# Initial load of x split by column halves rather than by token tiles, with one semaphore per half for the transposes

A Trainium2 kernel in raw Bass, reviewed for correctness before it was run.

## The reference

~~~python
import jax, jax.numpy as jnp
from jax import lax
import numpy as np
D_MODEL = 2048
BATCH = 1
SEQ = 256
DEPTH = 1
HEAD_DIM = 128
EPS = 1e-6
GDN_HEADS = 8
GDN_WIDTH = GDN_HEADS * HEAD_DIM
GDN_CONV = 4
GDN_CHUNK = 64
SWA_GROUPS = ((128, 1), (512, 4), (2048, 16))
SWA_HEADS_PER_GROUP = 4
SWA_HEADS = SWA_HEADS_PER_GROUP * len(SWA_GROUPS)
SWA_WIDTH = SWA_HEADS * HEAD_DIM
SWA_OUT_WIDTH = SWA_HEADS_PER_GROUP * HEAD_DIM
SWA_BLOCK = 128
ROPE_THETA = 10000.0
NEG_INF = -1e30
D_FF = 4 * D_MODEL
IN_SIZES = (3 * GDN_WIDTH, GDN_WIDTH, GDN_HEADS, GDN_HEADS, 3 * SWA_WIDTH, D_MODEL, D_MODEL)
IN_COLS = sum(IN_SIZES)
kernel_name = "hybrid_gdn_dilated_swa_block"
def _rmsnorm(x, w):
    x32 = x.astype(jnp.float32)
    y = x32 * lax.rsqrt(jnp.mean(jnp.square(x32), axis=-1, keepdims=True) + EPS)
    return (y * w.astype(jnp.float32)).astype(x.dtype)
def _l2norm(x):
    x32 = x.astype(jnp.float32)
    return x32 * lax.rsqrt(jnp.sum(jnp.square(x32), axis=-1, keepdims=True) + EPS)
def _split_cols(t):
    points, acc = [], 0
    for sz in IN_SIZES[:-1]:
        acc += sz
        points.append(acc)
    return jnp.split(t, points, axis=-1)
def _causal_conv(x, w):
    c = x.shape[-1]
    return lax.conv_general_dilated(
        x, w[:, None, :].astype(x.dtype), window_strides=(1,),
        padding=((GDN_CONV - 1, 0),), dimension_numbers=("NWC", "WIO", "NWC"),
        feature_group_count=c)
def _rope(x, positions):
    half = HEAD_DIM // 2
    inv_freq = ROPE_THETA ** (-jnp.arange(half, dtype=jnp.float32) / half)
    ang = positions.astype(jnp.float32)[..., None] * inv_freq
    cos = jnp.concatenate([jnp.cos(ang), jnp.cos(ang)], -1)[:, :, None, :]
    sin = jnp.concatenate([jnp.sin(ang), jnp.sin(ang)], -1)[:, :, None, :]
    x32 = x.astype(jnp.float32)
    rot = jnp.concatenate([-x32[..., half:], x32[..., :half]], -1)
    return (x32 * cos + rot * sin).astype(x.dtype)
def _gdn_chunked(q, k, v, g, beta):
    b, s, h, d = q.shape
    n = s // GDN_CHUNK
    def chunks(t):
        t = t.reshape((b, n, GDN_CHUNK, h) + t.shape[3:])
        return jnp.moveaxis(t, 3, 1)
    q, k, v, g, beta = (chunks(t) for t in (q, k, v, g, beta))
    G = jnp.cumsum(g, axis=-1)
    idx = jnp.arange(GDN_CHUNK)
    incl = idx[:, None] >= idx[None, :]
    strict = idx[:, None] > idx[None, :]
    diff = G[..., :, None] - G[..., None, :]
    decay = jnp.where(incl, jnp.exp(jnp.where(incl, diff, 0.0)), 0.0)
    k_beta = k * beta[..., None]
    a_kk = jnp.where(strict, jnp.einsum("bhnid,bhnjd->bhnij", k_beta, k) * decay, 0.0)
    eye = jnp.eye(GDN_CHUNK, dtype=q.dtype)
    rhs = jnp.concatenate([v * beta[..., None], k_beta * jnp.exp(G)[..., None]], axis=-1)
    sol = lax.linalg.triangular_solve(eye + a_kk, rhs, left_side=True, lower=True,
                                      unit_diagonal=True)
    u, w = sol[..., :d], sol[..., d:]
    a_qk = jnp.where(incl, jnp.einsum("bhnid,bhnjd->bhnij", q, k) * decay, 0.0)
    q_dec = q * jnp.exp(G)[..., None]
    g_last = G[..., -1]
    k_dec = k * jnp.exp(g_last[..., None] - G)[..., None]
    def step(state, inp):
        u_c, w_c, qd_c, aqk_c, kd_c, gl_c = inp
        v_new = u_c - jnp.einsum("bhcd,bhde->bhce", w_c, state)
        o_c = (jnp.einsum("bhcd,bhde->bhce", qd_c, state)
               + jnp.einsum("bhij,bhje->bhie", aqk_c, v_new))
        state = (state * jnp.exp(gl_c)[..., None, None]
                 + jnp.einsum("bhcd,bhce->bhde", kd_c, v_new))
        return state, o_c
    xs = tuple(jnp.moveaxis(t, 2, 0) for t in (u, w, q_dec, a_qk, k_dec, g_last))
    state0 = jnp.zeros((b, h, d, v.shape[-1]), q.dtype)
    _, o = lax.scan(step, state0, xs)
    o = jnp.moveaxis(o, 0, 2)
    return jnp.moveaxis(o, 1, 3).reshape(b, s, h, -1)
def _gdn_branch(qkv, z, a, bta, conv_w, a_log, dt_bias, norm_w):
    b, s, _ = qkv.shape
    qkv = jax.nn.silu(_causal_conv(qkv, conv_w))
    q, k, v = jnp.split(qkv, 3, axis=-1)
    q = _l2norm(q.reshape(b, s, GDN_HEADS, HEAD_DIM)) * (HEAD_DIM ** -0.5)
    k = _l2norm(k.reshape(b, s, GDN_HEADS, HEAD_DIM))
    v = v.reshape(b, s, GDN_HEADS, HEAD_DIM).astype(jnp.float32)
    beta = jax.nn.sigmoid(bta.astype(jnp.float32))
    g = -jnp.exp(a_log.astype(jnp.float32)) * jax.nn.softplus(
        a.astype(jnp.float32) + dt_bias.astype(jnp.float32))
    o = _gdn_chunked(q, k, v, g, beta)
    o = o * lax.rsqrt(jnp.mean(jnp.square(o), axis=-1, keepdims=True) + EPS)
    zh = z.reshape(b, s, GDN_HEADS, HEAD_DIM).astype(jnp.float32)
    o = o * norm_w.astype(jnp.float32) * jax.nn.silu(zh)
    return o.reshape(b, s, GDN_WIDTH).astype(qkv.dtype)
def _dilated_window_attention(q, k, v, n_back, dil):
    b, s, h, dh = q.shape
    L = s // dil
    nb = -(-L // SWA_BLOCK)
    Lp = nb * SWA_BLOCK
    def by_residue(t):
        t = t.reshape(b, L, dil, h, dh).transpose(0, 2, 1, 3, 4)
        t = jnp.pad(t, ((0, 0), (0, 0), (0, Lp - L), (0, 0), (0, 0)))
        return t.reshape(b, dil, nb, SWA_BLOCK, h, dh)
    def with_prev(t):
        prev = jnp.pad(t, ((0, 0), (0, 0), (1, 0), (0, 0), (0, 0), (0, 0)))[:, :, :-1]
        return jnp.concatenate([prev, t], axis=3)
    qb = by_residue(q)
    kk = with_prev(by_residue(k))
    vv = with_prev(by_residue(v))
    qi = jnp.arange(SWA_BLOCK)[:, None] + SWA_BLOCK
    kj = jnp.arange(2 * SWA_BLOCK)[None, :]
    dist = qi - kj
    blk = jnp.arange(nb)[:, None, None]
    valid = (dist >= 0) & (dist <= n_back) & ((blk - 1) * SWA_BLOCK + kj >= 0)
    scores = jnp.einsum("bdnqhc,bdnkhc->bdnhqk", qb, kk).astype(jnp.float32) * (HEAD_DIM ** -0.5)
    scores = jnp.where(valid[:, None], scores, NEG_INF)
    lse = jax.nn.logsumexp(scores, axis=-1)
    p = jnp.exp(scores - lse[..., None])
    o = jnp.einsum("bdnhqk,bdnkhc->bdnqhc", p.astype(v.dtype), vv)
    o = o.reshape(b, dil, Lp, h, dh)[:, :, :L].transpose(0, 2, 1, 3, 4).reshape(b, s, h, dh)
    lse = lse.transpose(0, 1, 2, 4, 3).reshape(b, dil, Lp, h)[:, :, :L]
    lse = lse.transpose(0, 2, 1, 3).reshape(b, s, h)
    return o, lse
def _swa_branch(qkv, positions, q_norm_w, k_norm_w):
    b, s, _ = qkv.shape
    q, k, v = jnp.split(qkv, 3, axis=-1)
    q = _rope(_rmsnorm(q.reshape(b, s, SWA_HEADS, HEAD_DIM), q_norm_w), positions)
    k = _rope(_rmsnorm(k.reshape(b, s, SWA_HEADS, HEAD_DIM), k_norm_w), positions)
    v = v.reshape(b, s, SWA_HEADS, HEAD_DIM)
    outs, lses = [], []
    for gi, (window, dil) in enumerate(SWA_GROUPS):
        hs = slice(gi * SWA_HEADS_PER_GROUP, (gi + 1) * SWA_HEADS_PER_GROUP)
        o, lse = _dilated_window_attention(q[:, :, hs], k[:, :, hs], v[:, :, hs], window // dil, dil)
        outs.append(o.astype(jnp.float32))
        lses.append(lse)
    wts = jax.nn.softmax(jnp.stack(lses), axis=0)
    o = jnp.sum(jnp.stack(outs) * wts[..., None], axis=0)
    return o.reshape(b, s, SWA_OUT_WIDTH).astype(qkv.dtype)
def setup_inputs(seed: int = 0) -> dict:
    key = jax.random.key(seed)
    ks = jax.random.split(key, 18)
    f32 = jnp.float32
    x = jax.random.normal(ks[0], (BATCH, SEQ, D_MODEL), f32)
    positions = jnp.broadcast_to(jnp.arange(SEQ, dtype=jnp.int32)[None, :], (BATCH, SEQ))
    ln1_w = 1.0 + 0.02 * jax.random.normal(ks[1], (DEPTH, D_MODEL), f32)
    w_in = jax.random.normal(ks[2], (DEPTH, D_MODEL, IN_COLS), f32) * D_MODEL ** -0.5
    gdn_conv_w = jax.random.normal(ks[3], (DEPTH, GDN_CONV, 3 * GDN_WIDTH), f32) * 0.5
    gdn_a_log = jnp.log(jax.random.uniform(ks[4], (DEPTH, GDN_HEADS), f32, 1.0, 16.0))
    dt = jnp.exp(jax.random.uniform(ks[5], (DEPTH, GDN_HEADS), f32, np.log(1e-3), np.log(1e-1)))
    gdn_dt_bias = dt + jnp.log(-jnp.expm1(-dt))
    gdn_norm_w = 1.0 + 0.02 * jax.random.normal(ks[6], (DEPTH, HEAD_DIM), f32)
    w_gdn_proj = jax.random.normal(ks[7], (DEPTH, GDN_WIDTH, D_MODEL), f32) * GDN_WIDTH ** -0.5
    swa_q_norm_w = 1.0 + 0.02 * jax.random.normal(ks[8], (DEPTH, HEAD_DIM), f32)
    swa_k_norm_w = 1.0 + 0.02 * jax.random.normal(ks[9], (DEPTH, HEAD_DIM), f32)
    w_swa_proj = jax.random.normal(ks[10], (DEPTH, SWA_OUT_WIDTH, D_MODEL), f32) * SWA_OUT_WIDTH ** -0.5
    w_out = jax.random.normal(ks[11], (DEPTH, D_MODEL, D_MODEL), f32) * D_MODEL ** -0.5
    ln2_w = 1.0 + 0.02 * jax.random.normal(ks[12], (DEPTH, D_MODEL), f32)
    w_ff1 = jax.random.normal(ks[13], (DEPTH, D_MODEL, D_FF), f32) * D_MODEL ** -0.5
    w_ff2 = jax.random.normal(ks[14], (DEPTH, D_FF, D_MODEL), f32) * D_FF ** -0.5
    return {"x": x, "positions": positions, "ln1_w": ln1_w, "w_in": w_in,
            "gdn_conv_w": gdn_conv_w, "gdn_a_log": gdn_a_log, "gdn_dt_bias": gdn_dt_bias,
            "gdn_norm_w": gdn_norm_w, "w_gdn_proj": w_gdn_proj,
            "swa_q_norm_w": swa_q_norm_w, "swa_k_norm_w": swa_k_norm_w,
            "w_swa_proj": w_swa_proj, "w_out": w_out, "ln2_w": ln2_w,
            "w_ff1": w_ff1, "w_ff2": w_ff2}
def reference(x, positions, ln1_w, w_in, gdn_conv_w, gdn_a_log, gdn_dt_bias, gdn_norm_w,
              w_gdn_proj, swa_q_norm_w, swa_k_norm_w, w_swa_proj, w_out, ln2_w, w_ff1, w_ff2):
    for l in range(DEPTH):
        h = _rmsnorm(x, ln1_w[l])
        proj = jnp.einsum("bsd,de->bse", h, w_in[l])
        gdn_qkv, gdn_z, gdn_a, gdn_b, swa_qkv, gate_a, gate_b = _split_cols(proj)
        o_a = _gdn_branch(gdn_qkv, gdn_z, gdn_a, gdn_b, gdn_conv_w[l], gdn_a_log[l],
                          gdn_dt_bias[l], gdn_norm_w[l])
        o_b = _swa_branch(swa_qkv, positions, swa_q_norm_w[l], swa_k_norm_w[l])
        y_a = jnp.einsum("bse,ed->bsd", o_a, w_gdn_proj[l])
        y_b = jnp.einsum("bse,ed->bsd", o_b, w_swa_proj[l])
        mixed = jax.nn.sigmoid(gate_a) * y_a + jax.nn.sigmoid(gate_b) * y_b
        x = x + jnp.einsum("bsd,de->bse", mixed, w_out[l])
        h = _rmsnorm(x, ln2_w[l])
        u = jax.nn.relu(jnp.einsum("bsd,df->bsf", h, w_ff1[l]))
        x = x + jnp.einsum("bsf,fd->bsd", jnp.square(u), w_ff2[l])
    return x
_drawn_inputs = setup_inputs
def setup_inputs(seed=0):
    import zlib
    import numpy as np
    out = dict(_drawn_inputs(seed))
    spreads = {}
    factors = {'ln1_w': 4.594,
     'gdn_norm_w': 8.0,
     'swa_q_norm_w': 8.0,
     'swa_k_norm_w': 8.0,
     'ln2_w': 13.141}
    for name, (base, spread) in spreads.items():
        noise = np.random.default_rng([zlib.crc32(name.encode()), seed]).standard_normal(out[name].shape)
        drawn = base * np.exp(spread * noise) if base else spread * noise
        out[name] = __import__('jax').numpy.asarray(drawn.astype(out[name].dtype))
    for name, factor in factors.items():
        out[name] = (out[name] * factor).astype(out[name].dtype)
    return out
~~~

## The kernel before

This version passed the check below.

Parts that the change does not touch are left out, as marked.

~~~python
import math
from contextlib import ExitStack
import concourse.bass as bass
import numpy as np
from concourse import mybir
F32 = mybir.dt.float32
F32R = mybir.dt.float32r
I32 = mybir.dt.int32
ALU = mybir.AluOpType
ACT = mybir.ActivationFunctionType
AX_X = mybir.AxisListType.X
P = 128
TT = 2
D = 2048
KC = D // P
N = 512
EPS = 1e-6
HG = 8
GW = HG * P
CONV = 4
DILS = (1, 4, 16)
NG = len(DILS)
HS = 4
WINDOW = 128
SW = NG * HS * P
FF = 4 * D
SCALE = P ** -0.5
NEG = -1e30
SIG_MIN = -44.0
TWO_PI_PARTS = (6.28125, 0.0019350051879882812, 3.0199159819e-07)
COL_GDN = 0
COL_Z = 3 * GW
COL_AB = COL_Z + GW
COL_SWA = COL_AB + 2 * HG
COL_GA = COL_SWA + 3 * SW
COL_GB = COL_GA + D
BASE = 1152
RAW = 4
PIECES = 4
FIRST_SPLITS = {3: (0, 1), 7: (2,), 11: (3,)}
LEVELS = 6
EVENTS = """x_ready w_rows w_bcast w_head pos_ready w_ab ident_made ones_made tri_made res_made swa_mask_made
    gdn_mask_made pad_made rows_turned cols_made res_product res_mask x_turned x_split_hi x_split_lo
    x_square sincos table ab_hi ab_split a_sq a_ss a_ln a_rs a_t1 a_t2 a_t12 a_newton a_roped a_turned a_stored
    ab_done g_sums g_exps b_turned b_xc b_conv b_clamp b_sig b_silu b_sq b_ss b_nl b_rn b_out b_z w_q
    w_scores w_masked w_max w_nm w_exp w_pturned w_pt w_pv w_rs w_o n_load n_rg n_rb n_kv n_rows n_rk
    n_kd n_rv n_diff n_min n_decay n_kk n_lt0 n_LT n_aq0 n_aq n_Ls n_P n_Pc n_TU n_T n_U n_u n_w n_vn
    n_wT n_S n_o0 n_Sc n_ws n_qs n_vn1 n_qe n_o1 n_oc n_sq n_nss n_nl n_nr n_on n_out d_turned d_hi d_lo
    m_mixed x_back e_turned e_hi e_lo e_square u_squared u_turned u_hi u_lo stored c_gate angles ab_act
    ab_vec g_vec n_init""".split()
def build_block(nc, x, positions, inv_freq, ln1_w, w_in, conv_w, a_log, dt_bias, gdn_norm_w, w_gdn_proj,
                q_norm_w, k_norm_w, w_swa_proj, w_out, ln2_w, w_ff1, w_ff2, out):
    ctx = ExitStack()
    with ctx:
        KB = 1024
        def sb(name, shape, dt, at):
            return nc.alloc_sbuf_tensor_at(name, shape, dt, offset=int(at * KB) + BASE)
        raw = sb("raw", [P, RAW, 4, N], F32, 0)
        hi = sb("hi", [P, PIECES, 2, N], F32R, 32)
        lo = sb("lo", [P, PIECES, 2, N], F32R, 48)
        st_hi = sb("st_hi", [P, KC, TT * P], F32R, 64)
        st_lo = sb("st_lo", [P, KC, TT * P], F32R, 80)
        ident = sb("ident", [P, P], F32, 96)
        ones = sb("ones", [P, P], F32, 96.5)
        tri = sb("tri", [P, P], F32, 97)
        lncol = sb("lncol", [P, 2 * KC], F32, 97.5)
        convcol = sb("convcol", [P, CONV * 3 * HG], F32, 97.75)
        gnw = sb("gnw", [P, P], F32, 98.25)
        small = sb("small", [P, 256], F32, 98.75)
        ab_s = sb("ab_s", [P, TT, 2 * HG], F32, 99.75)
        gdn_qkv = sb("gdn_qkv", [P, 3, HG, TT * P], F32, 100)
        zs = sb("zs", [P, TT, HG, P], F32, 124)
        swa_mask = sb("swa_mask", [P, NG, 2, P], F32, 132)
        o_b = sb("o_b", [P, TT, HS * P], F32, 140)
        swa_qk = sb("swa_qk", [P, 2, NG * HS, TT * P], F32, 144)
        swa_v = sb("swa_v", [P, TT, SW], F32, 168)
        x_tok = sb("x_tok", [P, TT, D], F32, 100)
        x_scr = sb("x_scr", [P, D], F32, 116)
        rows = sb("rows", [P, 2, P], F32, 124)
        bc = sb("bc", [P, 2, P], F32, 125)
        ab_raw = sb("ab_raw", [P, KC, 2 * HG], F32, 126)
        ab_whi = sb("ab_whi", [P, KC, 2 * HG], F32R, 127)
        ab_wlo = sb("ab_wlo", [P, KC, 2 * HG], F32R, 128)
        pos_i = sb("pos_i", [P, TT], I32, 129)
        arg = sb("arg", [P, 2, TT, P // 2], F32, 129.25)
        turns = sb("turns", [P, 2, TT, P // 2], F32, 130.25)
        invf = sb("invf", [P, P // 2], F32, 131.25)
        res_ind = sb("res_ind", [16, NG, P], F32, 200.5)
        xs = sb("xs", [P, TT, HS, P], F32, 180)
        sq = sb("sq", [P, TT, HS, P], F32, 184)
        t1 = sb("t1", [P, TT, HS, P], F32, 188)
        t2 = sb("t2", [P, TT, HS, P], F32, 192)
        rope_c = sb("rope_c", [P, 2, TT, P], F32, 196)
        rope_s = sb("rope_s", [P, 2, TT, P], F32, 198)
        stage = sb("stage", [P, TT, N], F32, 180)
        xc = sb("xc", [P, HS, TT * P + CONV], F32, 184)
        y2 = [sb("y_even", [P, HS, TT * P], F32, 188.25), sb("y_odd", [P, HS, TT * P], F32, 206.5)]
        e2 = [sb("e_even", [P, HS, TT * P], F32, 192.25), sb("e_odd", [P, HS, TT * P], F32, 210.5)]
        qc = sb("qc", [P, NG, TT * P], F32, 196.25)
        sc = sb("sc", [P, NG * TT * P], F32, 199.25)
        pt = sb("pt", [P, NG * TT * P], F32, 202.25)
        gates = sb("gates", [P, 2, 4, TT, N], F32, 144)
        o_a = sb("o_a", [P, TT, HG, P], F32, 132)
        lmask = sb("lmask", [P, LEVELS + 1, P], F32, 203)
        kqv = sb("kqv", [P, 3, 4 * P], F32, 176)
        LT = sb("LT", [P, 4, P], F32, 182)
        aq = sb("aq", [P, 4, P], F32, 184)
        Ls = sb("Ls", [P, 2, 4, P], F32, 186)
        Pm = sb("Pm", [P, 4, P], F32, 190)
        Tm = sb("Tm", [P, 4, P], F32, 192)
        Um = sb("Um", [P, 4, P], F32, 194)
        rv = sb("rv", [P, 4, P], F32, 196)
        rk = sb("rk", [P, 4, P], F32, 198)
        kd = sb("kd", [P, 4, P], F32, 200)
        state = sb("state", [P, 2, P], F32, 202)
        mix_hi = sb("mix_hi", [P, KC, TT * P], F32R, 100)
        mix_lo = sb("mix_lo", [P, KC, TT * P], F32R, 116)
        mixed = sb("mixed", [P, TT, N], F32, 140)
        part_b = sb("part_b", [P, 4, TT, N], F32, 198)
        oa_hi = sb("oa_hi", [P, HG, TT * P], F32R, 176)
        oa_lo = sb("oa_lo", [P, HG, TT * P], F32R, 184)
        ob_hi = sb("ob_hi", [P, HS, TT * P], F32R, 214.75)
        ob_lo = sb("ob_lo", [P, HS, TT * P], F32R, 218.75)
        x1 = sb("x1", [P, TT, D], F32, 144)
        x_scr2 = sb("x_scr2", [P, D], F32, 192)
        u_hi = sb("u_hi", [P, FF // 2 // P, TT * P], F32R, 100)
        u_lo = sb("u_lo", [P, FF // 2 // P, TT * P], F32R, 160)
        us = sb("us", [P, TT, N], F32, 192)
        uq = sb("uq", [P, TT, N], F32, 196)
        acc = ctx.enter_context(nc.psum_tensor("acc", [P, TT, N], F32))
        wk = ctx.enter_context(nc.psum_tensor("wk", [P, 6, N], F32))
        tb = wk[:, 0:2, :]
        tbv = tb.rearrange("p a (b t) -> p (a b) t", t=TT * P)
        def col(a, n):
            return small[:, a:a + n]
        ssx, lnx, rstd1 = col(0, 2), col(2, 2), col(4, 2)
        ss8, ln8, rs8 = col(8, 8), col(16, 8), col(24, 8)
        mx, nm, sm, rsm = col(32, 2), col(34, 2), col(36, 2), col(38, 2)
        posf = col(40, 2)
        alog_c, dt_c, ea_c = col(48, 8), col(56, 8), col(64, 8)
        beta, gg, Gc, kds, eG, beG, tmpa, tmpb, tmpc = (col(72 + 16 * n, 16) for n in range(9))
        nss, nln, nrs = col(216, 4), col(220, 4), col(224, 4)
        nt8 = col(234, 8)
        ssx2, lnx2, rstd2 = col(228, 2), col(230, 2), col(232, 2)
        def sem(name):
            return ctx.enter_context(nc.semaphore(name))
        landed = [sem(f"landed{i}") for i in range(RAW)]
        hi_ready, lo_ready = sem("hi_ready"), sem("lo_ready")
        piece_used = sem("piece_used")
        acc0_done = sem("acc0_done")
        acc_free = sem("acc_free")
        ev = {n: sem(n) for n in EVENTS}
        def wview(w):
            return w.rearrange("(k p) n -> p k n", p=P)
        w_in_v, w_a_v, w_b_v, w_o_v = wview(w_in), wview(w_gdn_proj), wview(w_swa_proj), wview(w_out)
        w_1_v, w_2_v = wview(w_ff1), wview(w_ff2)
        x_v = x.rearrange("(t p) d -> p t d", p=P)
        out_v = out.rearrange("(t p) d -> p t d", p=P)
        QA, QB, QC, QD = 0, 9, 17, 25
        QE = QD + 3
        QF0 = QE + 4
        QG0 = QF0 + 8
        QF1, QG1 = QG0 + 8, QG0 + 16
        Q_END = QG1 + 8
        GA_, GB_, GC_, GD_ = 0, 9, 17, 25
        GE = GD_ + 8
        GF0 = GE + 4
        GG0 = GF0 + 8
        GF1, GG1 = GG0 + 4, GG0 + 12
        def span(start, n):
            return slice(start, start + n) if isinstance(start, int) else bass.ds(start, n)
        def bcast(ap, axis, shape):
            return ap.unsqueeze(axis).to_broadcast(shape)
        block = ctx.enter_context(nc.Block())
        @block.sync
        def _(sp):
            def tile(q, j, w, k, c, first=False):
                if not first:
                    sp.wait_ge(lo_ready, 8 * q + 2 * j - 6)
                sp.dma_start(raw[:, j % RAW], w[:, k:k + 4, bass.ds(c, N)]).then_inc(landed[j % RAW], 16)
            def quad(q, w, k, c, first=False):
                for j in range(4):
                    tile(q, j, w, k + 4 * j, c, first)
            sp.dma_start(rows[0:KC, 0, :], ln1_w.rearrange("(k p) -> k p", p=P)).then_inc(ev["w_rows"], 16)
            sp.dma_start(rows[KC:2 * KC, 0, :], ln2_w.rearrange("(k p) -> k p", p=P)).then_inc(ev["w_rows"], 16)
            sp.dma_start(rows[0:96, 1, :], conv_w.rearrange("j (b p) -> (j b) p", p=P)).then_inc(ev["w_rows"], 16)
            for t in range(TT):
                sp.dma_start(x_tok[:, t], x_v[:, t]).then_inc(ev["x_ready"], 16)
            quad(0, w_in_v, 0, COL_SWA, first=True)
            quad(1, w_in_v, 0, COL_SWA + SW)
            with sp.Fori(1, 3) as i:
                quad(2 * i, w_in_v, 0, COL_SWA + N * i)
                quad(2 * i + 1, w_in_v, 0, COL_SWA + SW + N * i)
            with sp.Fori(0, 3) as i:
                quad(QA + 6 + i, w_in_v, 0, COL_SWA + 2 * SW + N * i)
            with sp.Fori(0, 8) as i:
                quad(QB + i, w_in_v, 0, COL_GDN + N * i)
            with sp.Fori(0, 4) as i:
                quad(QC + 2 * i, w_in_v, 0, COL_GA + N * i)
                quad(QC + 2 * i + 1, w_in_v, 0, COL_GB + N * i)
            for cg in range(4):
                tile(QD, cg, w_b_v, 0, N * cg)
            for cg in range(4):
                for j in range(2):
                    tile(QD, 4 + 2 * cg + j, w_a_v, 4 * j, N * cg)
            quad(QE, w_o_v, 0, 0)
            sp.wait_ge(ev["m_mixed"], 4)
            sp.dma_start(x1[:], x_v).then_inc(ev["x_back"], 16)
            with sp.Fori(1, 4) as i:
                quad(QE + i, w_o_v, 0, N * i)
            for half, (qf, qg) in enumerate(((QF0, QG0), (QF1, QG1))):
                with sp.Fori(0, 8) as i:
                    quad(qf + i, w_1_v, 0, FF // 2 * half + N * i)
                with sp.Fori(0, 4) as i:
                    quad(qg + 2 * i, w_2_v, 32 * half, N * i)
                    quad(qg + 2 * i + 1, w_2_v, 32 * half + 16, N * i)
        @block.gpsimd
        def _(pool):
            def select(out_, pattern, base, cm, op, fill, after, done):
                pool.wait_ge(*after)
                pool.affine_select(out=out_, in_=out_, compare_op=op, fill=fill, base=base, pattern=pattern,
                                   channel_multiplier=cm).then_inc(done, 1)
            pool.memset(ident[:], 0.0).then_inc(ev["ident_made"], 1)
            pool.memset(ones[:], 1.0).then_inc(ev["ones_made"], 1)
            pool.memset(tri[:], 1.0).then_inc(ev["tri_made"], 1)
            pool.memset(res_ind[:], 0.0).then_inc(ev["res_made"], 1)
            select(ident[:], [[-1, P]], 0, 1, ALU.not_equal, 1.0, (ev["ident_made"], 1), ev["ident_made"])
            select(tri[:], [[1, P]], 0, -1, ALU.is_ge, 0.0, (ev["tri_made"], 1), ev["tri_made"])
            for g, dil in enumerate(DILS):
                v = res_ind[0:dil, g, :].rearrange("r (m q) -> r m q", q=dil)
                select(v, [[0, P // dil], [1, dil]], 0, -1, ALU.not_equal, 1.0, (ev["res_made"], 1 + g), ev["res_made"])
            pool.wait_ge(ev["res_mask"], 1)
            v = swa_mask[:, :, 1, :]
            select(v, [[0, NG], [-1, P]], 0, 1, ALU.is_ge, NEG, (ev["res_mask"], 1), ev["swa_mask_made"])
            for g, dil in enumerate(DILS):
                if WINDOW * dil < TT * P - 1:
                    select(swa_mask[:, g, 0, :], [[1, P]], WINDOW * dil - P, -1, ALU.is_ge, NEG,
                           (ev["swa_mask_made"], 1), ev["swa_mask_made"])
            pool.wait_ge(ev["w_pt"], 2 * HS)
            pool.wait_ge(ev["w_pv"], 2 * HS)
            pool.memset(lmask[:], 0.0).then_inc(ev["gdn_mask_made"], 1)
            made = 1
            for l in range(LEVELS + 1):
                h = 1 << l
                nb = P // (2 * h)
                v = lmask[:, l, :].rearrange("p (b two c) -> p b two c", two=2, c=h)[:, :, 1, :]
                pool.wait_ge(ev["gdn_mask_made"], made)
                pool.memset(v, 1.0).then_inc(ev["gdn_mask_made"], 1)
                select(v, [[-2 * h, nb], [0, h]], 0, 1, ALU.is_ge, 0.0, (ev["gdn_mask_made"], made + 1),
                       ev["gdn_mask_made"])
                select(v, [[2 * h, nb], [0, h]], h - 1, -1, ALU.is_ge, 0.0, (ev["gdn_mask_made"], made + 2),
                       ev["gdn_mask_made"])
                made += 3
            pool.wait_ge(ev["gdn_mask_made"], made)
            with pool.Fori(0, 4) as i:
                pool.wait_ge(ev["n_LT"], i + 1)
                pool.wait_ge(ev["n_init"], 4 * i + 4)
                for l in range(LEVELS):
                    if l >= 2:
                        pool.wait_ge(ev["n_P"], 6 * i + l - 1)
                    pool.tensor_tensor(Ls[:, l % 2], LT[:], bcast(lmask[:, l + 1, :], 1, [P, 4, P]),
                                       ALU.mult).then_inc(ev["n_Ls"], 1)
        @block.tensor
        def _(pe):
            def group(q, g, n, sth, stl, i0=0, k0=0, mid={}, after={}):
                place = 0
                for pair in range(n // 2):
                    for t in range(TT):
                        for m in (2 * pair, 2 * pair + 1):
                            i = i0 + m
                            if t == 0:
                                pe.wait_ge(lo_ready, 8 * q + i + 1)
                            if m == 0:
                                pe.wait_ge(acc_free, 2 * g + 1 + t)
                            for kk in range(2):
                                for a, (w, v) in enumerate(((sth, hi), (stl, hi), (sth, lo))):
                                    last = pe.matmul(acc[:, t], w[:, k0 + 2 * m + kk, P * t:P * t + P],
                                                     v[:, i % PIECES, kk, :], start=m == 0 and kk == 0 and a == 0,
                                                     stop=m == n - 1 and kk == 1 and a == 2)
                            if t == 1:
                                last.then_inc(piece_used, 1)
                            elif m == n - 1:
                                last.then_inc(acc0_done, 1)
                            steps = after if place % 2 else mid
                            if place // 2 in steps:
                                steps[place // 2]()
                            place += 1
            def turn(src, dst, done):
                for b in range(4):
                    for t in range(TT):
                        last = pe.transpose(dst[:, b, P * t:P * t + P], src(t, b), ident[:])
                last.then_inc(done, 1)
            pe.wait_ge(ev["ident_made"], 2)
            pe.wait_ge(ev["w_rows"], 48)
            pe.transpose(wk[:, 4, 0:2 * KC], rows[0:2 * KC, 0, :], ident[0:2 * KC, 0:2 * KC])
            pe.transpose(wk[:, 4, P:P + 96], rows[0:96, 1, :], ident[0:96, 0:96]).then_inc(ev["rows_turned"], 1)
            pe.wait_ge(ev["res_made"], 1 + NG)
            for g, dil in enumerate(DILS):
                last = pe.matmul(wk[:, 5, P * g:P * g + P], res_ind[0:dil, g, :], res_ind[0:dil, g, :],
                                 start=True, stop=True)
            last.then_inc(ev["res_product"], 1)
            pe.wait_ge(ev["x_ready"], 32)
            for n, at in enumerate((0, 2, 4, 0)):
                if n == 2:
                    pe.wait_ge(ev["cols_made"], 2)
                    pe.wait_ge(ev["res_mask"], 1)
                if n == 3:
                    pe.wait_ge(ev["x_split_lo"], 4)
                dst = wk[:, at:at + 2, :].rearrange("p a (b t) -> p (a b) t", t=TT * P)
                turn(lambda t, b: x_tok[:, t, N * n + P * b:N * n + P * b + P], dst, ev["x_turned"])
            pe.sem_inc(piece_used, PIECES)
            pe.sem_inc(acc_free, TT)
            pe.wait_ge(ev["x_split_lo"], 4)
            def x_chunks(n):
                return lambda: pe.wait_ge(ev["x_split_lo"], n)
            def a_turn(n):
                def step():
                    pe.wait_ge(ev["a_roped"], n + 1)
                    if n:
                        pe.wait_ge(ev["a_stored"], n)
                    turn(lambda t, b: t1[:, t, b, :], tbv, ev["a_turned"])
                return step
            for g in range(9):
                if g == 0:
                    after = {1: x_chunks(8), 3: x_chunks(12), 5: x_chunks(16)}
                else:
                    after = {3: a_turn(g - 1)} if g <= 6 else {}
                group(g, g, 8, st_hi, st_lo, after=after)
            def b_turn(n):
                def step():
                    pe.wait_ge(acc_free, 2 * (GB_ + n) + 4)
                    if n == 0:
                        pe.wait_ge(ev["a_stored"], 6)
                    elif n == 1:
                        pe.wait_ge(ev["b_xc"], 1)
                    elif n <= 5:
                        pe.wait_ge(ev["b_nl"], n - 1)
                    turn(lambda t, b: stage[:, t, P * b:P * b + P], tbv, ev["b_turned"])
                return step
            def b_ss(n):
                def step():
                    pe.wait_ge(ev["b_xc"], n + 2)
                    pe.wait_ge(ev["b_sq"], n + 1)
                    for a in range(2):
                        squares = e2[n % 2][:, 2 * a:2 * a + 2, :].rearrange("p b t -> p (b t)")
                        last = pe.matmul(tb[:, a, :], ones[:], squares, start=True, stop=True)
                    last.then_inc(ev["b_ss"], 1)
                return step
            def w_sc(h, t):
                n = 2 * h + t
                def step():
                    pe.wait_ge(ev["w_q"], h + 1)
                    if n:
                        pe.wait_ge(ev["w_pt"], n)
                    nk = (t + 1) * P
                    for g in range(NG):
                        last = pe.matmul(wk[:, 2 + g * nk // N, g * nk % N:g * nk % N + nk], qc[:, g, P * t:P * t + P],
                                         swa_qk[:, 1, HS * g + h, 0:nk], start=True, stop=True)
                    last.then_inc(ev["w_scores"], 1)
                return step
            def w_ptr(h, t):
                n = 2 * h + t
                def step():
                    pe.wait_ge(ev["w_exp"], n + 1)
                    for b in range(NG * (t + 1)):
                        last = pe.transpose(wk[:, 2 + b // 4, P * (b % 4):P * (b % 4) + P], sc[:, P * b:P * b + P],
                                            ident[:])
                    last.then_inc(ev["w_pturned"], 1)
                return step
            def w_pv(h, t):
                n = 2 * h + t
                def step():
                    pe.wait_ge(ev["w_pt"], n + 1)
                    if n:
                        pe.wait_ge(ev["w_o"], n)
                    for g in range(NG):
                        for kt in range(t + 1):
                            b = g * (t + 1) + kt
                            at = P * (HS * g + h)
                            last = pe.matmul(wk[:, 4, 0:P], pt[:, P * b:P * b + P], swa_v[:, kt, at:at + P],
                                             start=b == 0, stop=b == NG * (t + 1) - 1)
                    last.then_inc(ev["w_pv"], 1)
                return step
            pe.wait_ge(ev["ab_split"], 1)
            for t in range(TT):
                for k in range(KC):
                    for a, (w, v) in enumerate(((st_hi, ab_whi), (st_lo, ab_whi), (st_hi, ab_wlo))):
                        last = pe.matmul(wk[:, 5, 2 * HG * t:2 * HG * t + 2 * HG], w[:, k, P * t:P * t + P],
                                         v[:, k, :], start=k == 0 and a == 0, stop=k == KC - 1 and a == 2)
            last.then_inc(ev["ab_done"], 1)
            def ob_turn():
                pe.wait_ge(ev["w_o"], 2 * HS)
                pe.wait_ge(ev["b_xc"], 6)
                turn(lambda t, b: o_b[:, t, P * b:P * b + P], tbv, ev["d_turned"])
            def g_sums():
                pe.wait_ge(ev["ab_vec"], 7)
                pe.matmul(wk[:, 5, 0:16], tri[:], gg, start=True, stop=True)
                pe.matmul(wk[:, 5, 16:32], ones[:], gg, start=True, stop=True).then_inc(ev["g_sums"], 1)
            for gi in range(8):
                h = gi // 2
                t = gi % 2
                after = {0: w_sc(h, t), 3: w_ptr(h, t), 5: w_pv(h, t)}
                if gi == 7:
                    after[6] = ob_turn
                if gi == 1:
                    after[7] = g_sums
                if 1 <= gi <= 6:
                    after[1] = b_turn(gi - 1)
                if 2 <= gi <= 5:
                    after[4] = b_ss(gi - 2)
                group(QB + gi, GB_ + gi, 8, st_hi, st_lo, after=after)
            W = [wk[:, 2 + n, :] for n in range(4)]
            def blk(ap, b):
                return ap[:, P * b:P * b + P]
            def gdn_steps(i):
                def turn_kv():
                    pe.wait_ge(ev["n_load"], i + 1)
                    pe.wait_ge(ev["n_rb"], i + 1)
                    for b in range(4):
                        pe.transpose(blk(W[0], b), blk(kqv[:, 1, :], b), ident[:])
                    for b in range(4):
                        last = pe.transpose(blk(W[1], b), blk(kqv[:, 2, :], b), ident[:])
                    last.then_inc(ev["n_kv"], 1)
                    pe.matmul(W[2], ones[:], Tm[:].rearrange("p b t -> p (b t)"), start=True, stop=True)
                    pe.matmul(W[3], ones[:], Um[:].rearrange("p b t -> p (b t)"), start=True, stop=True)\
                        .then_inc(ev["n_rows"], 1)
                def products():
                    pe.wait_ge(ev["n_rv"], i + 1)
                    for b in range(4):
                        pe.matmul(blk(W[0], b), blk(kqv[:, 1, :], b), blk(kqv[:, 1, :], b), start=True, stop=True)
                    for b in range(4):
                        last = pe.matmul(blk(W[1], b), blk(kqv[:, 1, :], b), blk(kqv[:, 0, :], b), start=True,
                                         stop=True)
                    last.then_inc(ev["n_kk"], 1)
                def level_a(l):
                    def step():
                        pe.wait_ge(ev["n_Ls"], 6 * i + l + 1)
                        if l:
                            pe.wait_ge(ev["n_T"], 5 * i + l)
                        else:
                            pe.wait_ge(ev["n_init"], 4 * i + 4)
                        for b in range(4):
                            last = pe.matmul(blk(W[0], b), Ls[:, l % 2, b, :], Tm[:, b, :], start=True, stop=True)
                        last.then_inc(ev["n_P"], 1)
                    return step
                def level_b(l):
                    h = 2 << l
                    def half(ap, which):
                        return ap.rearrange("p (n two c) -> p n two c", two=2, c=h)[:, :, which, :]
                    def step():
                        pe.wait_ge(ev["n_Pc"], 6 * i + l + 1)
                        if l:
                            pe.wait_ge(ev["n_U"], 6 * i + l)
                        else:
                            pe.wait_ge(ev["n_aq0"], i + 1)
                        if l < LEVELS - 1:
                            for b in range(4):
                                pe.matmul(W[1][:, 64 * b:64 * b + 64], Um[:, b, :], half(Pm[:, b, :], 0),
                                          start=True, stop=True)
                        for b in range(4):
                            last = pe.matmul(W[2][:, 64 * b:64 * b + 64], Pm[:, b, :], half(Um[:, b, :], 1),
                                             start=True, stop=True)
                        last.then_inc(ev["n_TU"], 1)
                    return step
                def solve():
                    pe.wait_ge(ev["n_U"], 6 * i + 6)
                    for b in range(4):
                        last = pe.matmul(blk(W[0], b), Um[:, b, :], rv[:, b, :], start=True, stop=True)
                    last.then_inc(ev["n_u"], 1)
                    for h in range(2):
                        last = pe.matmul(blk(W[1], h), rk[:, 2 * h + 1, :], Um[:, 2 * h + 1, :], start=True, stop=True)
                    last.then_inc(ev["n_w"], 1)
                def first_chunk():
                    pe.wait_ge(ev["n_vn"], i + 1)
                    for h in range(2):
                        last = pe.matmul(blk(W[2], h), kd[:, 2 * h, :], Pm[:, 2 * h, :], start=True, stop=True)
                    last.then_inc(ev["n_S"], 1)
                    for h in range(2):
                        last = pe.matmul(blk(W[3], 2 * h), aq[:, 2 * h, :], Pm[:, 2 * h, :], start=True, stop=True)
                    last.then_inc(ev["n_o0"], 1)
                def with_state():
                    pe.wait_ge(ev["n_wT"], i + 1)
                    pe.wait_ge(ev["n_Sc"], i + 1)
                    for h in range(2):
                        last = pe.matmul(blk(W[0], h), Tm[:, h, :], state[:, h, :], start=True, stop=True)
                    last.then_inc(ev["n_ws"], 1)
                    for h in range(2):
                        last = pe.matmul(blk(W[1], h), blk(kqv[:, 0, :], 2 * h + 1), state[:, h, :], start=True,
                                         stop=True)
                    last.then_inc(ev["n_qs"], 1)
                def second_chunk():
                    pe.wait_ge(ev["n_vn1"], i + 1)
                    for h in range(2):
                        last = pe.matmul(blk(W[3], 2 * h + 1), aq[:, 2 * h + 1, :], Pm[:, 2 * h + 1, :], start=True,
                                         stop=True)
                    last.then_inc(ev["n_o1"], 1)
                mid = {7 + l: level_a(l) for l in range(LEVELS)} | {13: solve, 14: first_chunk, 15: with_state}
                after = {7 + l: level_b(l) for l in range(LEVELS)} | {2: turn_kv, 4: products, 15: second_chunk}
                return [({m - 8 * n: f for m, f in mid.items() if m // 8 == n},
# ... lines 500 to 561 left out
        def _(act):
# ... lines 563 to 594 left out
            for k in range(KC):
# ... lines 596 to 602 left out
                if k == 3:
                    with nc.allow_non_contiguous_dma(reason="256 positions"):
                        act.dma_start(pos_i[:], positions.rearrange("(t p) -> p t", p=P)).then_inc(ev["pos_ready"], 16)
                    act.dma_start(invf[:], inv_freq.partition_broadcast(P)).then_inc(ev["pos_ready"], 16)
                    act.dma_start(bc[:, 0, :], q_norm_w.partition_broadcast(P)).then_inc(ev["w_bcast"], 16)
                    act.dma_start(bc[:, 1, :], k_norm_w.partition_broadcast(P)).then_inc(ev["w_bcast"], 16)
                    act.dma_start(gnw[:], gdn_norm_w.partition_broadcast(P)).then_inc(ev["w_head"], 16)
                    act.dma_start(alog_c, a_log.partition_broadcast(P)).then_inc(ev["w_head"], 16)
                    act.dma_start(dt_c, dt_bias.partition_broadcast(P)).then_inc(ev["w_head"], 16)
                    act.dma_start(ab_raw[:], w_in_v[:, :, COL_AB:COL_AB + 2 * HG]).then_inc(ev["w_ab"], 16)
            def sines():
                f(arg[:], arg[:], ACT.Sin, (ev["angles"], 13), ev["sincos"])
                act.preload_act_table_set("natural_log_exp_and_others")
            def x_sum(t):
                def step():
                    f(x_scr[:], x_tok[:, t], ACT.Square, (ev["x_square"], t) if t else None, ev["x_square"],
                      accum_out=ssx[:, t:t + 1])
                return step
            def x_factor():
                f(lnx, ssx, ACT.Ln, (ev["x_square"], 2), ev["x_square"], scale=1.0 / D, bias=EPS)
                f(rstd1, lnx, ACT.Exp, (ev["x_square"], 3), ev["x_square"], scale=-0.5)
                f(ab_whi[:], ab_raw[:], ACT.Copy, (ev["w_ab"], 16), ev["ab_hi"])
                act.wait_ge(ev["x_square"], 4)
            def a_store(which, i, n):
# ... lines 627 to 700 left out
            def ab_chain():
# ... lines 702 to 705 left out
                f(tmpc, tmpc, ACT.Ln, (ev["ab_act"], 4), ev["ab_act"], bias=1.0)
                f(ea_c, alog_c, ACT.Exp, (ev["w_head"], 48), ev["ab_act"])
            def ob_hi_step():
                f(ob_hi[:], tbv, ACT.Copy, (ev["d_turned"], 1), ev["d_hi"])
# ... lines 710 to 858 left out
        def _(dve):
# ... lines 860 to 898 left out
            def angles():
                dve.wait_ge(ev["pos_ready"], 32)
                dve.tensor_copy(posf, pos_i[:]).then_inc(ev["angles"], 1)
                for t in range(TT):
# ... lines 903 to 919 left out
            def tables():
                dve.wait_ge(ev["sincos"], 1)
                dve.wait_ge(ev["w_bcast"], 32)
                for w in range(2):
                    for half in range(2):
# ... lines 925 to 965 left out
            def w_soft(h, t):
                n = 2 * h + t
                w = NG * (t + 1) * P
                def step():
                    if n:
                        dve.wait_ge(ev["w_pturned"], n)
                    dve.wait_ge(ev["swa_mask_made"], 2)
                    mask = swa_mask[:] if t else swa_mask[:, :, 1:2, :]
                    v = "p (g a k) -> p g a k"
# ... lines 975 to 1027 left out
            def z_clamp(n):
                def step():
# ... lines 1030 to 1034 left out
                    tt_(z_part(n), z_part(n), gnw[:].unsqueeze(1).unsqueeze(1).to_broadcast([P, TT, 4, P]), ALU.mult,
                        (ev["w_head"], 48), ev["b_z"])
                return step
            def z_out(n):
# ... lines 1039 to 1046 left out
            def ab_chain():
                dve.wait_ge(ev["ab_done"], 1)
                dve.wait_ge(ev["w_head"], 48)
                for t in range(TT):
                    ts_(ab_s[:, t], wk[:, 5, 16 * t:16 * t + 16], rstd1[:, t:t + 1], None, ALU.mult, None, None,
# ... lines 1052 to 1272 left out
def kernel(**inputs):
# ... lines 1274 to 1288 left out
    args = [nc.dram_tensor(n, a.shape, mybir.dt.from_np(a.dtype), kind="ExternalInput").ap()
            for n, a in arrays.items()]
    out = nc.dram_tensor("out_x", (TT * P, D), F32, kind="ExternalOutput").ap()
# ... lines 1292 to 1295 left out
~~~

## The change

The input x is now loaded as two column halves, each covering both token tiles, instead of one token tile per DMA. Each half has its own semaphore, `x_left` or `x_right`. The first two rounds of TensorE transposes touch only columns 0 to 1023, so they can start once the left half lands, while the right half is still in flight. The aim is to shorten the wait at the head of the kernel without changing any arithmetic.

~~~diff
--- before.py
+++ after.py
@@ -38,9 +38,9 @@
 RAW = 4
 PIECES = 4
 FIRST_SPLITS = {3: (0, 1), 7: (2,), 11: (3,)}
 LEVELS = 6
-EVENTS = """x_ready w_rows w_bcast w_head pos_ready w_ab ident_made ones_made tri_made res_made swa_mask_made
+EVENTS = """x_left x_right w_rows w_bcast w_head pos_ready w_ab ident_made ones_made tri_made res_made swa_mask_made
     gdn_mask_made pad_made rows_turned cols_made res_product res_mask x_turned x_split_hi x_split_lo
     x_square sincos table ab_hi ab_split a_sq a_ss a_ln a_rs a_t1 a_t2 a_t12 a_newton a_roped a_turned a_stored
     ab_done g_sums g_exps b_turned b_xc b_conv b_clamp b_sig b_silu b_sq b_ss b_nl b_rn b_out b_z w_q
     w_scores w_masked w_max w_nm w_exp w_pturned w_pt w_pv w_rs w_o n_load n_rg n_rb n_kv n_rows n_rk
@@ -183,10 +183,10 @@
                     tile(q, j, w, k + 4 * j, c, first)
             sp.dma_start(rows[0:KC, 0, :], ln1_w.rearrange("(k p) -> k p", p=P)).then_inc(ev["w_rows"], 16)
             sp.dma_start(rows[KC:2 * KC, 0, :], ln2_w.rearrange("(k p) -> k p", p=P)).then_inc(ev["w_rows"], 16)
             sp.dma_start(rows[0:96, 1, :], conv_w.rearrange("j (b p) -> (j b) p", p=P)).then_inc(ev["w_rows"], 16)
-            for t in range(TT):
-                sp.dma_start(x_tok[:, t], x_v[:, t]).then_inc(ev["x_ready"], 16)
+            sp.dma_start(x_tok[:, :, 0:D // 2], x_v[:, :, 0:D // 2]).then_inc(ev["x_left"], 16)
+            sp.dma_start(x_tok[:, :, D // 2:D], x_v[:, :, D // 2:D]).then_inc(ev["x_right"], 16)
             quad(0, w_in_v, 0, COL_SWA, first=True)
             quad(1, w_in_v, 0, COL_SWA + SW)
             with sp.Fori(1, 3) as i:
                 quad(2 * i, w_in_v, 0, COL_SWA + N * i)
@@ -298,10 +298,10 @@
             for g, dil in enumerate(DILS):
                 last = pe.matmul(wk[:, 5, P * g:P * g + P], res_ind[0:dil, g, :], res_ind[0:dil, g, :],
                                  start=True, stop=True)
             last.then_inc(ev["res_product"], 1)
-            pe.wait_ge(ev["x_ready"], 32)
             for n, at in enumerate((0, 2, 4, 0)):
+                pe.wait_ge(ev["x_left" if n < 2 else "x_right"], 16)
                 if n == 2:
                     pe.wait_ge(ev["cols_made"], 2)
                     pe.wait_ge(ev["res_mask"], 1)
                 if n == 3:
~~~

## The check

The check is the build for the chip, then a run in the instruction-level simulator with its race detector on. The run must end, and the outputs must be finite and agree with the reference within bounds. The ways it can end:

A. it passes
B. a data race: two accesses to the same memory (SBUF, PSUM or DRAM) that nothing orders, a PSUM bank conflict among them
C. a semaphore race: a wait that different increments can meet, or an increment or clear that is not ordered with a wait and can change what the wait sees
D. deadlock or hang: instructions wait on each other for ever, whether the build finds the cycle, the simulator stops, or the run times out
E. NaN or inf turns up in an output or on the way
F. wrong values: finite, but they differ from the reference by more than the check allows
G. a read of memory that was never written or still holds another tile's data, or an access out of bounds
H. the build refuses the kernel: no space, an operand or instruction that the hardware rules do not allow, or a check of the builder such as low-precision accumulation
I. the chip stops the program with an error

## The review, before the run

**DMA shapes.** `x_tok[:, :, 0:D // 2]` is [128, 2, 1024], and `x_v[:, :, 0:D // 2]` has the same shape under `"(t p) d -> p t d"`. The second DMA covers columns 1024 to 2047. Together they write every byte of `x_tok` exactly once. Partitions stay in dim 0 and the last dim is contiguous. The later `sp.dma_start(x1[:], x_v)` already uses the same view. Safe.

**Columns against waits on TensorE.** Round n reads `x_tok[:, t, N * n + P * b : ...]` for b = 0..3 and both t.
- Rounds 0 and 1 read columns 0–511 and 512–1023, all in the left half, and wait on `x_left`.
- Rounds 2 and 3 read 1024–1535 and 1536–2047, all in the right half, and wait on `x_right`.
- Both token tiles of a half arrive in one DMA, so one wait covers t = 0 and t = 1.

**Counts.** Each new semaphore has one DMA, which adds 16, and every wait is for 16. That is the full count, so a partial landing cannot satisfy it. Two DMAs no longer share a semaphore. Repeating a wait already met is harmless, and none of this sits in a loop.

**Leftover names.** `x_ready` had one producer site and one wait, and both are replaced. `EVENTS` declares both new names. An omitted use would fail with a missing key at build. The omitted regions are stated to be untouched, and none is visible.

**Other readers of `x_tok`.** This place deserves the least trust. `x_sum(t)` on ScalarE reads the full row `x_tok[:, t]`, and its wait is `(ev["x_square"], t) if t else None`. For t = 0 it has no wait of its own.
- Formerly any wait on `x_turned` ≥ 1 implied that all of x had landed. Now counts 1 and 2 imply only the left half, so ScalarE must have seen at least 3.
- `x_sum` is defined at the top level of the ScalarE body, after the `for k in range(KC)` loop, so it can only run after that loop.
- The loop walks all 16 chunks, apparently the hi split of the transposed x. Chunks 8–11 need round 2 and chunks 12–15 need round 3.
- So ScalarE should have waited for `x_turned` = 4, which TensorE raises after its `x_right` wait. The order is DMA, TensorE, `x_turned`, ScalarE, by happens-before.
- The loop's wait lines are omitted, so this is an inference. However, the loop could not have produced a correct `st_hi` without reaching round 4.

**Reuse of the `x_tok` region.** `gdn_qkv` overlays it at 100 KB. Its writers had to follow the `x_sum` reads and the transposes before, and the `x_sum` reads and the transposes of rounds 2 and 3 follow both DMAs. No overwrite guard changed. `x_scr` starts at 116 KB, where `x_tok` ends, and `rows` sits at 124 KB. No overlap.

**PSUM.** Rounds still use banks 0–1, 2–3, 4–5 and 0–1 of `wk`. Round 2 keeps `cols_made` ≥ 2 and `res_mask` ≥ 1. Round 3 keeps `x_split_lo` ≥ 4 before reusing banks 0–1. An earlier start of round 0 meets no earlier use of banks 0–1.

**Deadlock.** SP issues both x DMAs before any wait of its own, since `quad(0, ..., first=True)` also issues unguarded. The `x_right` wait placed ahead of `cols_made` and `res_mask` depends on nothing from TensorE. The right half does not depend on ScalarE's early DMAs at `k == 3`. No cycle.

**Semaphore budget.** `EVENTS` goes from 123 to 124 names. With the nine others that makes 133, against 256 in hardware as the Trainium skill's main page states. Some may be reserved, but one more is unlikely to cross a limit.

**Numerics.** The same bytes reach the same addresses, and no arithmetic instruction changes.

Chances: A 0.93, B 0.03, C 0.005, D 0.005, E 0.003, F 0.005, G 0.01, H 0.01, I 0.002.

Forecast: A

## The result

The version passed the check.

## An earlier try

An earlier version of this change failed with a semaphore race:

~~~text
SemaphoreRace: PE (I-823) waits for semaphore $109 x_ready >= 16, which can be met by SP (I-129) (incremented it to 16) and also by SP (I-130) (incremented it to 32): on hardware the wait may pass after either.
~~~

From that version to this one:

~~~diff
--- before.py
+++ after.py
@@ -33,19 +33,19 @@
 COL_AB = COL_Z + GW
 COL_SWA = COL_AB + 2 * HG
 COL_GA = COL_SWA + 3 * SW
 COL_GB = COL_GA + D
 BASE = 1152
 RAW = 4
 PIECES = 4
 FIRST_SPLITS = {3: (0, 1), 7: (2,), 11: (3,)}
 LEVELS = 6
-EVENTS = """x_ready w_rows w_bcast w_head pos_ready w_ab ident_made ones_made tri_made res_made swa_mask_made
+EVENTS = """x_left x_right w_rows w_bcast w_head pos_ready w_ab ident_made ones_made tri_made res_made swa_mask_made
     gdn_mask_made pad_made rows_turned cols_made res_product res_mask x_turned x_split_hi x_split_lo
     x_square sincos table ab_hi ab_split a_sq a_ss a_ln a_rs a_t1 a_t2 a_t12 a_newton a_roped a_turned a_stored
     ab_done g_sums g_exps b_turned b_xc b_conv b_clamp b_sig b_silu b_sq b_ss b_nl b_rn b_out b_z w_q
     w_scores w_masked w_max w_nm w_exp w_pturned w_pt w_pv w_rs w_o n_load n_rg n_rb n_kv n_rows n_rk
     n_kd n_rv n_diff n_min n_decay n_kk n_lt0 n_LT n_aq0 n_aq n_Ls n_P n_Pc n_TU n_T n_U n_u n_w n_vn
     n_wT n_S n_o0 n_Sc n_ws n_qs n_vn1 n_qe n_o1 n_oc n_sq n_nss n_nl n_nr n_on n_out d_turned d_hi d_lo
     m_mixed x_back e_turned e_hi e_lo e_square u_squared u_turned u_hi u_lo stored c_gate angles ab_act
     ab_vec g_vec n_init""".split()
 def build_block(nc, x, positions, inv_freq, ln1_w, w_in, conv_w, a_log, dt_bias, gdn_norm_w, w_gdn_proj,
@@ -178,21 +178,20 @@
                 if not first:
                     sp.wait_ge(lo_ready, 8 * q + 2 * j - 6)
                 sp.dma_start(raw[:, j % RAW], w[:, k:k + 4, bass.ds(c, N)]).then_inc(landed[j % RAW], 16)
             def quad(q, w, k, c, first=False):
                 for j in range(4):
                     tile(q, j, w, k + 4 * j, c, first)
             sp.dma_start(rows[0:KC, 0, :], ln1_w.rearrange("(k p) -> k p", p=P)).then_inc(ev["w_rows"], 16)
             sp.dma_start(rows[KC:2 * KC, 0, :], ln2_w.rearrange("(k p) -> k p", p=P)).then_inc(ev["w_rows"], 16)
             sp.dma_start(rows[0:96, 1, :], conv_w.rearrange("j (b p) -> (j b) p", p=P)).then_inc(ev["w_rows"], 16)
-            for half in range(2):
-                cols = slice(D // 2 * half, D // 2 * half + D // 2)
-                sp.dma_start(x_tok[:, :, cols], x_v[:, :, cols]).then_inc(ev["x_ready"], 16)
+            sp.dma_start(x_tok[:, :, 0:D // 2], x_v[:, :, 0:D // 2]).then_inc(ev["x_left"], 16)
+            sp.dma_start(x_tok[:, :, D // 2:D], x_v[:, :, D // 2:D]).then_inc(ev["x_right"], 16)
             quad(0, w_in_v, 0, COL_SWA, first=True)
             quad(1, w_in_v, 0, COL_SWA + SW)
             with sp.Fori(1, 3) as i:
                 quad(2 * i, w_in_v, 0, COL_SWA + N * i)
                 quad(2 * i + 1, w_in_v, 0, COL_SWA + SW + N * i)
             with sp.Fori(0, 3) as i:
                 quad(QA + 6 + i, w_in_v, 0, COL_SWA + 2 * SW + N * i)
             with sp.Fori(0, 8) as i:
                 quad(QB + i, w_in_v, 0, COL_GDN + N * i)
@@ -295,19 +294,19 @@
             pe.wait_ge(ev["w_rows"], 48)
             pe.transpose(wk[:, 4, 0:2 * KC], rows[0:2 * KC, 0, :], ident[0:2 * KC, 0:2 * KC])
             pe.transpose(wk[:, 4, P:P + 96], rows[0:96, 1, :], ident[0:96, 0:96]).then_inc(ev["rows_turned"], 1)
             pe.wait_ge(ev["res_made"], 1 + NG)
             for g, dil in enumerate(DILS):
                 last = pe.matmul(wk[:, 5, P * g:P * g + P], res_ind[0:dil, g, :], res_ind[0:dil, g, :],
                                  start=True, stop=True)
             last.then_inc(ev["res_product"], 1)
             for n, at in enumerate((0, 2, 4, 0)):
-                pe.wait_ge(ev["x_ready"], 16 * (n // 2 + 1))
+                pe.wait_ge(ev["x_left" if n < 2 else "x_right"], 16)
                 if n == 2:
                     pe.wait_ge(ev["cols_made"], 2)
                     pe.wait_ge(ev["res_mask"], 1)
                 if n == 3:
                     pe.wait_ge(ev["x_split_lo"], 4)
                 dst = wk[:, at:at + 2, :].rearrange("p a (b t) -> p (a b) t", t=TT * P)
                 turn(lambda t, b: x_tok[:, t, N * n + P * b:N * n + P * b + P], dst, ev["x_turned"])
             pe.sem_inc(piece_used, PIECES)
             pe.sem_inc(acc_free, TT)
~~~

## Why

Nothing in the arithmetic or the addresses differs from the version that passed before. The change only alters how x is divided between two DMAs and when TensorE may read it. The question is whether each transpose is ordered after the bytes it reads.

**Which half each round needs.** The source is `x_tok[:, t, N * n + P * b:N * n + P * b + P]` with N = 512, P = 128 and b from 0 to 3. Rounds 0 and 1 read columns 0 to 1023, and rounds 2 and 3 read 1024 to 2047. The DMAs write `x_tok[:, :, 0:D // 2]` and `x_tok[:, :, D // 2:D]`, both with D = 2048. Each half carries both values of t, so the choice `"x_left" if n < 2 else "x_right"` matches the read exactly.

**Why two semaphores.** The earlier try decides this point. It split x in the same place and let both DMAs add 16 to `x_ready`. TensorE waited for `16 * (n // 2 + 1)`, which is 16 in rounds 0 and 1. The detector reported that a wait of 16 "can be met by SP (I-129) (incremented it to 16) and also by SP (I-130) (incremented it to 32)".

SP issues the two DMAs with no wait between them, so increments of both may be mixed in the count. If increments of the right half had helped to fill the count, round 0 could have transposed columns that had not landed. The Trainium skill's page "DMA: Bandwidth & Descriptors" states that two in-flight DMAs on one semaphore can fill each other's counts, and advises one semaphore per in-flight slot.

In the present version each semaphore has one DMA, and 16 is that DMA's full count, so only the intended transfer can meet the wait. The shown fix changes only the names in `EVENTS`, the two DMA lines and the wait.

**Why the original was also sound.** Its two DMAs shared `x_ready`, but TensorE waited for 32, the sum of both. Order of completion cannot matter at the total. The same reasoning covers `w_rows` at 48. The fault appears when a wait names part of a count that DMAs in flight share.

**Other readers.** `x_sum` on ScalarE reads a whole token row `x_tok[:, t]`, and for t = 0 it passes no wait of its own. It is defined after the loop over the KC chunks, so its instructions follow that loop. The loop's waits are left out above. The pass under the race detector agrees with ScalarE having seen a round that follows the `x_right` wait, but the printed code does not show the line that does it.

**No new cycle.** SP issues both x DMAs before its first wait, and `quad(0, ..., first=True)` adds none. The wait on `x_right` comes ahead of `cols_made` and `res_mask` on TensorE, and nothing TensorE does later is needed for it to be met.

**Slips that would break it (not run).** Testing `n < 3` would let round 2 read the right half before it lands. Leaving one DMA on the other's semaphore would starve the wait that lost its DMA and make the shared count ambiguous again.

The run shows that the split passes the check in the simulator. It gives no time, so whether the head of the kernel became shorter is not settled.

## On a chip

The simulator pass does not show which half lands first on a chip or how much later the other one lands. By the Trainium skill's page "DMA: Bandwidth & Descriptors", completion is not FIFO per issuing engine and only the full count of 16 means that all data has landed; the code waits for that count on a separate semaphore for each half. No chip run is shown.

## The review in hindsight

The forecast was right. The steps that decided it were the match of rounds to column halves and the count, "Two DMAs no longer share a semaphore", which is the very point on which the earlier try failed. The review stated it in one line and did not say that splitting the wait while keeping one semaphore would be a race.

It placed least trust in `x_sum`, and it was open that the loop's waits were an inference. Its reasoning about the order is sound on the printed code: a step defined after the loop cannot be emitted inside it. What the loop waits for is not printed. One phrase is loose. It speaks of "reaching round 4" although the rounds are numbered 0 to 3 everywhere else.

## What to carry to other kernels

When a load is split so that a consumer can start on the first part, give each DMA its own semaphore. Where two DMAs in flight share a semaphore, check that the wait for either asks for the full sum of both; a wait for a partial sum can be met by the wrong transfer, whatever the issue order. Then look for readers that need all of the data and relied on the old single wait, and trace which later event now implies that both parts have landed.
